# Hybrid encoder: gated mixing, retention, top-k sparse attention, convolutional feed-forward

A Trainium2 kernel in Tile, and a series of changes to it. Each change is traced through the code, then its result is given.

The kernel runs `d["layers"]` layers over nine 128-row tiles, with tile `DEC` holding the decode rows. In each layer TensorE projects through split float32r operands (`mm3`, `proj`), and the results feed a gated branch, indexer scores in `sc[i]`, a retention branch and an attention whose keys are limited by a bias. That bias comes from `search`, which finds a threshold per row bit by bit in `cand`, and from `select`, which turns scores and threshold into 0 or -`BIG`. Python closures (`run`, those in `fills`, `advance`, `work`) fix the order in which instructions are traced. Tracked reads and writes of tiles order the engines, and the slots of each tag, among them the PSUM banks behind `bank`, limit how far work runs ahead.

## The inputs

The reference program's inputs, by name, type and shape:

~~~text
x_prompt: float32 [1, 1024, 1024]
x_sample: float32 [8, 16, 1024]
cache_b_k: float32 [2, 8, 256, 64]
cache_b_v: float32 [2, 8, 256, 64]
cache_b_kidx: float32 [2, 8, 256, 32]
state_ret: float32 [2, 8, 6, 64, 64]
state_ffn_conv: float32 [2, 8, 2, 2816]
w_in: float32 [2, 1024, 2856]
a_ln_g: float32 [2, 256]
a_ln_b: float32 [2, 256]
a_ws: float32 [2, 4, 128, 128]
a_bs: float32 [2, 4, 128]
c_gn_g: float32 [2, 384]
w_out: float32 [2, 1024, 1024]
ln1_g: float32 [2, 1024]
ln1_b: float32 [2, 1024]
w_gate: float32 [2, 1024, 2816]
w_up: float32 [2, 1024, 2816]
conv_w: float32 [2, 3, 2816]
conv_b: float32 [2, 2816]
w_down: float32 [2, 2816, 1024]
ln2_g: float32 [2, 1024]
ln2_b: float32 [2, 1024]
~~~

## The kernel

This version passes the check below. Parts that the changes do not touch are left out, as marked.

~~~python
import math
from contextlib import ExitStack
import numpy as np
import concourse.bass as bass
import concourse.tile as tile
from concourse import mybir
from concourse._compat import with_exitstack
F32 = mybir.dt.float32
F32R = mybir.dt.float32r
BF = mybir.dt.bfloat16
F16 = mybir.dt.float16
I32 = mybir.dt.int32
AF = mybir.ActivationFunctionType
ALU = mybir.AluOpType
AX = mybir.AxisListType
PSUM = bass.MemoryType.PSUM
P = 128
D = 1024
KC = 8
NP = 8
NT = 9
DEC = 4
G1 = [0, 1, 2, 3, 4]
G2 = [5, 6, 7, 8]
NF = 22
DEPTH = 2
SLABP = 150
LOWP = 1500
DECF, DECS, FILL, LAGA = 8, 1, (1, 2, 2), 1
SETS = ((2, 3, 8), (4, 7), (5, 6))
ALPHA = (2 * DEPTH) ** 0.25
EPS = 1e-5
BIG = float(2.0 ** 100)
LOW = -3.0e38
TOPK = 256
TOPK_S = 68
SELT = list(range(2, NP))
FG = [(0, 2), (2, 4), (6, 4), (10, 4), (14, 4), (18, 4)]
def pt(i):
    return i if i < 4 else i + 1
@with_exitstack
def hybrid_encoder(ctx: ExitStack, tc: tile.TileContext, d: dict):
    nc = tc.nc
    ctx.enter_context(nc.allow_low_precision(reason="float32r parts of exact splits"))
    def pool(name, bufs=1, space=None, st=None, right=False):
        kw = dict(name=name, bufs=bufs)
        if space is not None:
            kw["space"] = space
        kw["reuse_waits"] = "tile"
        if right:
            kw["side"] = "right"
        return (st or ctx).enter_context(tc.tile_pool(**kw))
# ... lines 53 to 57 left out
    dramp = ctx.enter_context(tc.tile_pool(name="dramp", bufs=1, space=bass.MemoryType.DRAM))
    ident = cp.tile([P, P], F32, name="ident")
    mhalf = cp.tile([P, 40], F32, name="mhalf")
    nc.vector.memset(mhalf, -0.5)
    tm = cp.tile([P, P], F32, name="tm")
    bm = cp.tile([P, P], F32, name="bm")
    identb = cp.tile([P, P], BF, name="identb")
    xd = dramp.tile([NT, P, D], F32, name="xd")
    def bank(name):
        return ps1.tile([P, 512], F32, tag="ps1", name=name)
    def bcast_rows(ap1d, n):
        return bass.AP(tensor=ap1d.tensor, offset=ap1d.offset, ap=[[0, P], [1, n]])
    def load_slab(src, eng):
        n = src.shape[-1]
        h = slabp.tile([P, 2368], F32R, tag="sh", name="slab_h")[:, :n]
        l = slabp.tile([P, 2368], F32R, tag="sl", name="slab_l")[:, :n]
        for c in range(2):
            s = slice(c * n // 2, (c + 1) * n // 2)
            raw = rawp.tile([P, 1184], F32, tag="raw", name="raw")[:, :n // 2]
# ... lines 77 to 89 left out
    PP, VV, VP = (nc.gpsimd, nc.gpsimd), (nc.vector, nc.vector), (nc.vector, nc.gpsimd)
# ... lines 91 to 104 left out
    def next_slab(src):
        i = next_slab.i
        assert plan[i][0].offset == src.offset and plan[i][0].tensor.name == src.tensor.name
        while len(loaded) < min(len(plan), i + 2):
            loaded.append(load_slab(*plan[len(loaded)]))
        next_slab.i += 1
        out, loaded[i] = loaded[i], None
        return out
    next_slab.i = 0
    late = []
    def run(units, lag=1):
        for a, b in units:
            a()
            late.append(b)
            while len(late) > lag:
                late.pop(0)()
    def flush():
        while late:
            late.pop(0)()
    def mm3(out, lh, ll, rh, rl, first, last):
        nc.tensor.matmul(out, lh, rh, start=first, stop=False)
        nc.tensor.matmul(out, lh, rl, start=False, stop=False)
        nc.tensor.matmul(out, ll, rh, start=False, stop=last)
    def proj(out, xt, h, l, n):
        hv = h.rearrange("p (k n) -> p k n", k=KC)
        lv = l.rearrange("p (k n) -> p k n", k=KC)
        for k in range(KC):
            mm3(out, xt[:, 0, k, :], xt[:, 1, k, :], hv[:, k, :], lv[:, k, :], k == 0, k == KC - 1)
    xg1 = xgp.tile([P, 2, KC, 640], F32R, name="xg1")
    xg2 = xgp.tile([P, 2, KC, 512], F32R, name="xg2")
# ... lines 135 to 139 left out
    def transpose_into(xt, src):
        for c in range(2):
            b = bank("trx")
            bv = b.rearrange("p (k t) -> p k t", k=4)
            for k in range(4):
                nc.tensor.transpose(bv[:, k, :], src[:, (4 * c + k) * P:(4 * c + k + 1) * P], ident)
            put_hl(xt, 4 * c, 4, bv)
    def rstd_of(dst, var):
        n = dst.shape[-1]
        nc.vector.tensor_scalar(dst, var, EPS, None, op0=ALU.add)
        nc.gpsimd.tensor_tensor(dst, dst, mhalf[:dst.shape[0], :n], ALU.pow)
    def row_stats(r, sp):
        st = sp.tile([P, 2, 6], F32, tag="bnst", name="bnst", bufs=2)
        mv = sp.tile([P, 2], F32, tag="bnmv", name="bnmv", bufs=2)
        sc = sp.tile([P, 2], F32, tag="bnsc", name="bnsc", bufs=2)
        for c in range(2):
            nc.vector.bn_stats(st[:, c, :], r[:, c * 512:(c + 1) * 512])
        nc.vector.bn_aggr(mv, st)
        rstd_of(sc[:, 0:1], mv[:, 1:2])
        return mv, sc
    def norm_rows(r, sp):
        mv, sc = row_stats(r, sp)
        nc.vector.scalar_tensor_tensor(sc[:, 1:2], mv[:, 0:1], -1.0, sc[:, 0:1], op0=ALU.mult, op1=ALU.mult)
        nc.scalar.activation(r, r, AF.Identity, bias=sc[:, 1:2], scale=sc[:, 0:1])
    def affine_rows(r, g, b, engs):
        engs[0].tensor_tensor(r, r, g, ALU.mult)
        engs[1].tensor_tensor(r, r, b, ALU.add)
    pending = {}
    st0 = ExitStack()
    ip0 = pool("ip0", 4, st=st0, right=True)
    xins = {}
    def first_load(j, eng):
        xins[j] = ip0.tile([P, D], F32, name="xin")
# ... lines 173 to 193 left out
    for L in range(d["layers"]):
        last_layer = L == d["layers"] - 1
        mixd = dramp.tile([NT, P, 640], F32, name=f"mixd{L}")
# ... lines 197 to 200 left out
        for i in SELT:
            sc[i] = scp.tile([P, P * (i + 1)], F32, name=f"sc{i}")
        sc[8] = scp.tile([P, 384], F32, name="sc8")
        wsc = scp.tile([P, NT, 8], F32, name="wsc")
        cand, cnt, thr, xin_, rej = [], [], [], [], []
        for q, tl in enumerate(SETS):
            n = len(tl)
            cand.append(scp.tile([P, n], I32, name=f"cand{q}"))
            cnt.append(scp.tile([P, n], F32, name=f"cnt{q}"))
            thr.append(scp.tile([P, n], F32, name=f"thr{q}"))
            xin_.append(scp.tile([P, n], I32, name=f"xin{q}"))
            rej.append(scp.tile([P, n], F32, name=f"rej{q}"))
        spare = scp.tile([P, 1024], F32, name="spare")
        junkv = spare[:, 0:512].bitcast(BF)
        junka = spare[:, 512:1024].bitcast(BF)
        thx = [scp.tile([P, len(tl)], F32, name=f"thx{q}") for q, tl in enumerate(SETS)]
        lmg = scp.tile([P, NT], F32, name="lmg")
        need = scp.tile([P, NT], F32, name="need")
        both = scp.tile([P, 512], F32, name="both")
        prel = both[:, 0:256].bitcast(F16)
        eql = both[:, 256:512].bitcast(BF)
        lay_v = ExitStack()
        vp = pool(f"vp{L}", 1, st=lay_v)
        vbuf = vp.tile([P, NT, 256], F32, name="vbuf")
        alg = both[:, 0:256]
        nc.sync.dma_start(alg, bcast_rows(d["a_ln_g"][L], 256))
        alb = both[:, 256:512]
        nc.sync.dma_start(alb, bcast_rows(d["a_ln_b"][L], 256))
        ap_ = pool(f"ap{L}", 2, st=lay_v)
        lay_i = ExitStack()
        ip = pool(f"idx{L}", 2, st=lay_i)
        kis = ip.tile([P, NP, P], F32R, name="kis", bufs=1)
        kflat = kis.rearrange("p i t -> p (i t)")
        kin = ip.tile([P, P], F32R, name="kin", bufs=1)
        tsel = ip.tile([P, P], F32, name="tsel", bufs=1)
        nc.sync.dma_start(tsel, d["c_tsel"])
        mask8 = ip.tile([P, 8], F32, name="mask8", bufs=1)
        nc.sync.dma_start(mask8, d["c_mask8"])
        selw = ip.tile([P, 240], F32, name="selw", bufs=1)
        nc.sync.dma_start(selw, d["c_selw"])
        own = ip.tile([P, P], F32, name="own", bufs=1)
# ... lines 242 to 246 left out
        def a_v(j):
            ready(j)
            if j not in (G1[-1], G2[-1]):
                ready(j + 1)
            pv = bank("pv")
            proj(pv[:, :296], xts[j], *sv, 296)
            nc.scalar.activation(vbuf[:, j, :], pv[:, :256], AF.Gelu_apprx_tanh)
            pk = pv[:, 256:296]
            kif = ip.tile([P, 32], F32, name="kif")
            nc.scalar.copy(kif, pk[:, 0:32])
            nc.sync.dma_start(d["o_ki"][L, j], kif)
            nc.vector.tensor_scalar(wsc[:, j, :], pk[:, 32:40], 1.0 / 16, None, op0=ALU.mult)
            ks = ip.tile([P, 4, 32], F32R, name="ks", bufs=3)
            nc.scalar.copy(ks[:, 0:2, :], pk[:, None, 0:32].to_broadcast([P, 2, 32]))
            nc.vector.tensor_tensor(ks[:, 2:4, :], pk[:, None, 0:32].to_broadcast([P, 2, 32]),
                                    ks[:, 0:2, :].bitcast(F32), ALU.subtract)
            hold["ks", j] = ks
        def a_turn(j):
            ks = hold.pop(("ks", j))
            kt = bank("kt")
            nc.tensor.transpose(kt[:, :P], ks.rearrange("p a e -> p (a e)").bitcast(F32), ident)
            dst = kin if j == DEC else kis[:, j if j < 4 else j - 1, :]
            nc.scalar.copy(dst, kt[:, :P])
        def a_norm(j0, n):
            ng = 4 * n
            vv = vbuf[:, j0:j0 + n, :].rearrange("p j (g e) -> p (j g) e", e=64)
            s1 = ap_.tile([P, 12], F32, name="s1")[:, :ng]
            nc.vector.tensor_reduce(s1, vv, AX.X, ALU.add)
            nc.vector.tensor_scalar(s1, s1, 1.0 / 64, None, op0=ALU.mult)
            nc.vector.tensor_tensor(vv, vv, s1[:, :, None].to_broadcast([P, ng, 64]), ALU.subtract)
            sq = spare[:, 512:1024].rearrange("p (g e) -> p g e", e=64)[:, :ng]
            nc.scalar.activation(sq, vv, AF.Square)
            s2 = ap_.tile([P, 12], F32, name="s2")[:, :ng]
            nc.vector.tensor_reduce(s2, sq, AX.X, ALU.add)
            nc.vector.tensor_scalar(s2, s2, 1.0 / 64, None, op0=ALU.mult)
            rstd_of(s2, s2)
            nc.vector.tensor_tensor(vv, vv, s2[:, :, None].to_broadcast([P, ng, 64]), ALU.mult)
            v3 = vbuf[:, j0:j0 + n, :]
            nc.gpsimd.tensor_tensor(v3, v3, alg[:, None, :].to_broadcast([P, n, 256]), ALU.mult)
            nc.gpsimd.tensor_tensor(v3, v3, alb[:, None, :].to_broadcast([P, n, 256]), ALU.add)
        def idx_proj(j):
            qs = None
            if j >= 2:
                pq = bank("pq")
                proj(pq[:, :256], xts[j], *sq_, 256)
                qs = ip.tile([P, 8, 2, 2, 32], F32R, name="qs", bufs=1)
                pqv = pq[:, :256].rearrange("p (h e) -> p h e", h=8)[:, :, None, :].to_broadcast([P, 8, 2, 32])
                nc.scalar.copy(qs[:, :, :, 0, :], pqv)
                nc.vector.tensor_tensor(qs[:, :, :, 1, :], pqv, qs[:, :, :, 0, :].bitcast(F32), ALU.subtract)
            hold[j] = qs
        def idx_turn(j):
            qs = hold.pop(j)
            if qs is None:
                return
            if j == DEC:
                qT = ip.tile([P, 8, P], F32R, name="qTd", bufs=1)
            else:
                qT = ip.tile([P, 8, P], F32R, name="qT", bufs=2)
            for c in range(2):
                tb = bank("tb")
                tv = tb.rearrange("p (h t) -> p h t", h=4)
                for h in range(4):
                    nc.tensor.transpose(tv[:, h, :], qs[:, 4 * c + h].rearrange("p a b e -> p (a b e)").bitcast(F32), ident)
                if j == DEC:
                    nc.scalar.copy(qT.rearrange("p (b h) t -> p (b h t)", b=8).rearrange("p (b h t) -> p h b t", b=8, h=8)[:, 4 * c:4 * c + 4],
                                   tv.rearrange("p h (b t) -> p h b t", b=8))
                else:
                    nc.scalar.copy(qT[:, 4 * c:4 * c + 4, :], tv)
            qTs[j] = qT
        def halves(w):
            return (1, w) if w <= 512 else (2, w // 2)
        def score(i, h0, h1):
            j = pt(i)
            w = P * (i + 1)
            nh, wh = halves(w)
            for h in range(h0, h1):
                for a in range(nh):
                    s = slice(a * wh, (a + 1) * wh)
                    lg = bank("lgi")
                    nc.tensor.matmul(lg[:, :wh], qTs[j][:, h, :], kflat[:, s], start=True, stop=True)
                    rl = ip.tile([P, 512], F32, name="rl", bufs=3)
                    nc.scalar.activation(rl[:, :wh], lg[:, :wh], AF.Relu)
                    if h == 0:
                        nc.vector.tensor_scalar(sc[i][:, s], rl[:, :wh], wsc[:, j, 0:1], None, op0=ALU.mult)
                    else:
                        nc.vector.scalar_tensor_tensor(sc[i][:, s], rl[:, :wh], wsc[:, j, h:h + 1], sc[i][:, s],
                                                       op0=ALU.mult, op1=ALU.add)
            if h1 == 8:
                nc.vector.memset(sc[i][0:64, w - 64:w], LOW)
        dq = {}
        def decode_weights():
            wm = ip.tile([P, 8, 8], F32, name="wm", bufs=1)
# ... lines 339 to 342 left out
            wm2 = ip.tile([P, 8, 8], F32, name="wm2", bufs=1)
            nc.vector.tensor_tensor(wm2, pw[:, :64].rearrange("p (b h) -> p b h", b=8),
                                    mask8[:, None, :].to_broadcast([P, 8, 8]), ALU.mult)
            wht = ip.tile([P, 8], F32, name="wht", bufs=1)
            nc.vector.tensor_reduce(wht, wm2, AX.X, ALU.add)
            dq["w"] = wht
        def decode_score(b):
            rk = ip.tile([P, 256], F32, name="rk")
            for q in range(4):
                nc.sync.dma_start(rk[32 * q:32 * q + 32], d["ckiT"][L, :, b * 256:(b + 1) * 256])
            kch = ip.tile([P, 256], F32R, name="kch", bufs=1)
            kic = ip.tile([P, 256], F32R, name="kic")
            nc.scalar.copy(kic[0:64], rk[0:64])
            nc.scalar.copy(kch[64:128], rk[64:128])
            nc.gpsimd.tensor_tensor(kic[64:128], rk[64:128], kch[64:128].bitcast(F32), ALU.subtract)
            qT, wht = qTs[DEC], dq["w"]
            lg = bank("lgd")
            nc.tensor.matmul(lg[:, 0:256], qT[:, b, :], kic, start=True, stop=True)
            nc.tensor.matmul(lg[:, 256:384], qT[:, b, :], kin, start=True, stop=True)
            rl = ip.tile([P, 384], F32, name="rld", bufs=1)
            nc.vector.tensor_scalar(rl[:, :384], lg[:, :384], 0.0, wht[:, b:b + 1], op0=ALU.max, op1=ALU.mult)
            dq["rl", b] = rl
        def decode_sum(b):
            if b == 0:
                dq["acc"] = bank("accs")
            acc = dq["acc"]
            nc.tensor.matmul(acc[:, :384], selw[:, 112 - 16 * b:240 - 16 * b], dq.pop(("rl", b))[:, :384], start=b == 0, stop=b == 7)
            if b == 7:
                nc.scalar.copy(sc[8][:, :256], acc[:, :256])
                nc.vector.tensor_tensor(sc[8][:, 256:384], acc[:, 256:384], own, ALU.mult)
                nc.vector.tensor_scalar(own, own, -LOW, LOW, op0=ALU.mult, op1=ALU.add)
                nc.vector.tensor_tensor(sc[8][:, 256:384], sc[8][:, 256:384], own, ALU.add)
        def a_u(j):
            pu = bank("pu")
            proj(pu[:, :256], xts[j], *su, 256)
            u = up.tile([P, 256], F32, name="u")
            nc.scalar.activation(u, pu[:, :256], AF.Gelu_apprx_tanh)
            hold["u", j] = u
        def a_gate(j):
            u = hold.pop(("u", j))
            psg = bank("psg")
            w = 1 if j == DEC else 0
            for g in range(4):
                gs = slice(64 * g, 64 * g + 64)
                nc.tensor.matmul(psg[:, gs], wst[:, w, g, :], vbuf[:, j, gs], start=True, stop=True)
            ma = up.tile([P, 256], F32, name="ma")
            for g in range(4):
                gs = slice(64 * g, 64 * g + 64)
                nc.vector.scalar_tensor_tensor(ma[:, gs], psg[:, gs], ab[:, w, g:g + 1], u[:, gs],
                                               op0=ALU.add, op1=ALU.mult)
            nc.sync.dma_start(mixd[j, :, 0:256], ma)
        def nop():
            pass
        fills = [(pt(i), lambda i=i, h=h: score(i, h, h + 2)) for i in range(2, 8) for h in range(0, 8, 2)]
        def dec_unit(b):
            if b > 0:
                decode_sum(b - 1)
            if b < 8:
                decode_score(b)
        fills.insert(DECF, (DEC, decode_weights))
        for b in range(9):
            fills.insert(DECF + 1 + DECS * b + b, (DEC, lambda b=b: dec_unit(b)))
        def fill(n):
            for _ in range(n):
                k = next((k for k, f in enumerate(fills) if f[0] in qTs), None)
                if k is not None:
                    fills.pop(k)[1]()
        def with_fill(f, n):
            def g():
                f()
                fill(n)
            return g
        def turned(j):
            while any(f[0] == j - 2 for f in fills) and j - 2 in qTs and j - 2 != DEC:
                fill(1)
            idx_turn(j)
        units = []
        for k, j in enumerate(range(NT)):
            units.append((lambda j=j: a_v(j), with_fill(lambda j=j: a_turn(j), FILL[0])))
            if j >= 2:
                units.append((lambda j=j: idx_proj(j), with_fill(lambda j=j: idx_turn(j), FILL[1])))
            if j in (2, 4, 6):
                units.append((lambda: None, lambda j=j: a_norm(j - 2, 2)))
        run(units, LAGA)
        flush()
        a_norm(6, 2)
        a_norm(8, 1)
# ... lines 430 to 432 left out
        wst = up.tile([P, 2, 4, P], F32, name="wst", bufs=1)
        nc.sync.dma_start(wst, d["a_wsT"][L])
        ab = up.tile([P, 2, 4], F32, name="ab", bufs=1)
        nc.sync.dma_start(ab, d["a_bs"][L])
        nc.gpsimd.tensor_tensor(wst[:, 0], wst[:, 0], tm[:, None, :].to_broadcast([P, 4, P]), ALU.mult)
        nc.gpsimd.tensor_tensor(wst[:, 1], wst[:, 1], bm[:, None, :].to_broadcast([P, 4, P]), ALU.mult)
        su = next_slab(d["w_s"][L, 8])
        run([(lambda j=j: a_u(j), with_fill(lambda j=j: a_gate(j), FILL[2])) for j in range(NT)])
        flush()
        fill(len(fills))
        nc.sync.dma_start(d["o_av"][L], vbuf[:, DEC, :])
        lay_i.close()
        lay_v.close()
        lay_u.close()
        def kof(i):
            return TOPK_S if i == 8 else TOPK
        def count_lt(q, c, i):
            w = sc[i].shape[1]
            nc.vector.tensor_scalar(junkv[:, :w], sc[i], cand[q][:, c:c + 1].bitcast(F32), None,
                                    op0=ALU.is_lt, op1=ALU.add, accum_out=cnt[q][:, c:c + 1])
        def sum_sign(dst, q, c, i):
            w = sc[i].shape[1]
            nc.scalar.activation(junka[:, :w], sc[i], AF.Sign, bias=cand[q][:, c:c + 1].bitcast(F32), scale=-1.0,
                                 accum_out=dst)
        def search(q):
            tl = SETS[q]
            signs = q > 0
            nc.vector.memset(cand[q], 0)
            for c, i in enumerate(tl):
                nc.vector.memset(thr[q][:, c:c + 1], float(sc[i].shape[1] - kof(i)))
                if signs:
                    nc.vector.memset(thx[q][:, c:c + 1], float(sc[i].shape[1] - 2 * kof(i)))
            for b in range(31, -1, -1):
                for c, i in enumerate(tl):
                    if not signs or b == 31:
                        count_lt(q, c, i)
                    else:
                        sum_sign(cnt[q][:, c:c + 1], q, c, i)
                nc.vector.tensor_tensor(rej[q], cnt[q], thr[q] if not signs or b == 31 else thx[q], ALU.is_gt)
                if b == 31:
                    nc.vector.tensor_scalar(xin_[q], rej[q], -1.0, None, op0=ALU.mult)
                    nc.vector.tensor_scalar(cand[q], xin_[q], 1 << 30, None, op0=ALU.bitwise_xor)
                else:
                    nc.vector.tensor_scalar(xin_[q], rej[q], float(1 << b), float(1 << (b - 1)) if b else 0.0,
                                            op0=ALU.mult, op1=ALU.add)
                    nc.vector.tensor_tensor(cand[q], cand[q], xin_[q], ALU.bitwise_xor)
                yield
            if signs:
                nc.vector.tensor_copy(xin_[q], cand[q])
                nc.vector.tensor_scalar(cand[q], cand[q], 0x7FFFFFFF, None, op0=ALU.bitwise_and)
                nc.vector.scalar_tensor_tensor(cand[q].bitcast(F32), cand[q].bitcast(F32), 1.25 * 2.0 ** -24, xin_[q].bitcast(F32),
                                               op0=ALU.mult, op1=ALU.add)
                for c, i in enumerate(tl):
                    count_lt(q, c, i)
                nc.vector.tensor_tensor(rej[q], cnt[q], thr[q], ALU.is_gt)
                nc.vector.copy_predicated(cand[q], rej[q].bitcast(I32), xin_[q])
                yield
        bias = {}
        def select(q, c, dst, pre, eq):
            i = SETS[q][c]
            w = sc[i].shape[1]
            T = cand[q][:, c:c + 1].bitcast(F32)
            sum_sign(lmg[:, i:i + 1], q, c, i)
            nc.vector.tensor_scalar(eq, sc[i], T, None, op0=ALU.is_equal)
            nc.vector.tensor_tensor_scan(pre, eq, eq, 0.0, op0=ALU.add, op1=ALU.max)
            nc.vector.tensor_tensor(need[:, i:i + 1], lmg[:, i:i + 1], pre[:, w - 1:w], ALU.add)
            nc.vector.tensor_scalar(need[:, i:i + 1], need[:, i:i + 1], 0.5, kof(i) - 0.5 * w, op0=ALU.mult, op1=ALU.add)
            nc.vector.scalar_tensor_tensor(eq, pre, need[:, i:i + 1], eq, op0=ALU.is_le, op1=ALU.mult)
            nc.vector.scalar_tensor_tensor(eq, sc[i], T, eq, op0=ALU.is_gt, op1=ALU.add)
            nc.vector.tensor_scalar(dst, eq, -1.0, BIG, op0=ALU.add, op1=ALU.mult)
            bias[i] = dst
        def searches():
            gens = [search(q) for q in range(len(SETS))]
            while gens:
                for g in list(gens):
                    if next(g, 0) is not None:
                        gens.remove(g)
                    yield
            for c, i in enumerate(SETS[0]):
                w = sc[i].shape[1]
                select(0, c, sc[i].bitcast(BF)[:, :w], prel[:, :w], eql[:, :w])
                yield
        todo_search = searches()
        n_search = 2 * 33 + 33 + 2 + 3
        def advance():
            advance.due += n_search / 60.0
            while advance.due >= 1.0:
                advance.due -= 1.0
                with tc.high_priority(offset=-LOWP):
                    next(todo_search, 0)
        advance.due = 0.0
        lay_c = ExitStack()
        c1 = pool(f"c1_{L}", 1, st=lay_c)
        cw = pool(f"cw{L}", 2, st=lay_c)
        cosb = c1.tile([P, NT, 32], F32, name="cosb")
        nc.sync.dma_start(cosb, d["c_cos"])
        sinb = c1.tile([P, NT, 2, 32], F32, name="sinb")
        nc.sync.dma_start(sinb, d["c_sin"])
        decp = c1.tile([P, 2, 3, 4], F32, name="decp")
        nc.sync.dma_start(decp, d["c_dec"])
        gch = c1.tile([P, 2, 3], F32, name="gch")
        nc.sync.dma_start(gch, d["c_gch"])
        mask4 = c1.tile([P, 4, P], F32, name="mask4")
        nc.sync.dma_start(mask4, d["c_mask4"])
        m8 = c1.tile([P, 8], F32, name="m8")
        nc.sync.dma_start(m8, d["c_mask8"])
        gng = c1.tile([P, 384], F32, name="gng")
        nc.sync.dma_start(gng, bcast_rows(d["c_gn_g"][L], 384))
        nc.gpsimd.tensor_scalar(gng, gng, 0.5, None, op0=ALU.mult)
        qbd = c1.tile([P, NT, 2, P], F32, name="qbd")
        nc.gpsimd.memset(qbd[0:64, :, 1, :], 0.0)
        nc.gpsimd.memset(qbd[64:128, :, 0, :], 0.0)
        kdT = c1.tile([P, NT, P], F32, name="kdT")
        kd = c1.tile([P, NT, P], F32, name="kd")
        yb = c1.tile([P, NT, P], F32, name="yb")
        sg = c1.tile([P, NT, P], F32, name="sg")
        sqc = c1.tile([P, 5, P], F32, name="sqc")
        qdd = c1.tile([P, 2, P], F32, name="qdd")
        def c_qk(p, j, slab):
# ... lines 552 to 554 left out
            t1 = cw.tile([P, 4, 2, 32], F32, name="t1")
# ... lines 556 to 558 left out
            t2 = cw.tile([P, 4, 2, 32], F32, name="t2")
# ... lines 560 to 565 left out
            qd = cw.tile([P, 2, 64], F32, name="qd", bufs=4)
# ... lines 567 to 573 left out
        def c_turn(p, j, qd_of):
# ... lines 575 to 581 left out
            if j == DEC:
                for h in range(2):
                    dup = cw.tile([P, 2, 64], F32, name="dup")
# ... lines 585 to 588 left out
                    qm = cw.tile([P, 4, P], F32, name="qm")
                    nc.gpsimd.tensor_tensor(qm, qdd[:, h:h + 1, :].to_broadcast([P, 4, P]), mask4, ALU.mult)
                    hold["qm", h] = qm
        def c_vg(p, j, slab, st):
# ... lines 593 to 596 left out
            pm = cw.tile([P, 2, P], F32, name="pm")
# ... lines 598 to 600 left out
            v = cw.tile([P, P], F32, name="vc")
            nc.scalar.copy(v, pv[:, 0:P])
            th = cw.tile([P, P], F32, name="th")
# ... lines 604 to 606 left out
            if j == DEC:
                for h in range(2):
                    vx = cw.tile([P, 8, 64], F32, name="vx")
# ... lines 610 to 612 left out
        def c_out(p, j, st):
            pm, v = st.pop(j)
            py = bank("py")
            R = st.get("R")
            if j != DEC:
# ... lines 618 to 625 left out
                Rn = cw.tile([P, 64], F32, name="Rn")
# ... lines 627 to 632 left out
            else:
# ... lines 634 to 641 left out
                nc.scalar.copy(yb[:, j, :], py[:, :P])
                ru = hold.pop("ru")
                nc.vector.tensor_tensor(ru, pso, ru, ALU.add)
                nc.vector.tensor_scalar(ru, ru, gch[:, 1, p:p + 1], None, op0=ALU.mult)
                nc.sync.dma_start(d["o_ret_s"][L, p], ru)
        def c_norm(p, j0, n):
            yj = yb[:, j0:j0 + n, :]
            sj = sg[:, j0:j0 + n, :]
            yv = yj.rearrange("p j (h e) -> p (j h) e", h=2)
            s1 = cw.tile([P, 10], F32, name="cs1")[:, :2 * n]
            s2 = cw.tile([P, 10], F32, name="cs2")[:, :2 * n]
            sqv = sqc[:, :n, :].rearrange("p j (h e) -> p (j h) e", h=2)
            def mean():
                nc.vector.tensor_reduce(s1, yv, AX.X, ALU.add)
                nc.vector.tensor_scalar(s1, s1, 1.0 / 64, None, op0=ALU.mult)
                nc.gpsimd.tensor_tensor(yv, yv, s1[:, :, None].to_broadcast([P, 2 * n, 64]), ALU.subtract)
            def var():
                nc.scalar.activation(sqv, yv, AF.Square)
                nc.vector.tensor_reduce(s2, sqv, AX.X, ALU.add)
                nc.vector.tensor_scalar(s2, s2, 1.0 / 64, None, op0=ALU.mult)
                rstd_of(s2, s2)
            def scale():
                nc.gpsimd.tensor_tensor(sj, sj, gng[:, None, p * P:(p + 1) * P].to_broadcast([P, n, P]), ALU.mult)
                nc.gpsimd.tensor_tensor(yv, yv, s2[:, :, None].to_broadcast([P, 2 * n, 64]), ALU.mult)
            def gate():
                nc.gpsimd.tensor_tensor(yj, yj, sj, ALU.mult)
                nc.sync.dma_start(mixd[j0:j0 + n, :, 256 + p * P:256 + (p + 1) * P].rearrange("j p e -> p j e"), yj)
            stages.extend([mean, var, scale, gate])
        stages = []
        def tick():
            advance()
            if stages:
                stages.pop(0)()
        for p in range(3):
            slab = next_slab(d["w_s"][L, 2 + 2 * p])
            for h in range(2):
                r0 = cw.tile([P, 4, 64], F32, name="r0")
                nc.sync.dma_start(r0, d["r0s"][L, 2 * p + h])
                hold["r0", h] = r0
            ru = cw.tile([P, 512], F32, name="ru", bufs=1)
# ... lines 682 to 705 left out
        kA = bp.tile([P, NP, P], F32R, name="kA")
        kB = bp.tile([P, NP, P], F32R, name="kB")
        kAf = kA.rearrange("p i t -> p (i t)")
        kBf = kB.rearrange("p i t -> p (i t)")
        vh = bp.tile([P, NT, 64], F32R, name="vh")
        vl = bp.tile([P, NT, 64], F32R, name="vl")
        biash = {i: bp.tile([P, sc[i].shape[1]], BF, name=f"bias{i}") for i in (4, 5, 6, 7)}
        lay_b1 = ExitStack()
        b1 = pool(f"b1_{L}", 2, st=lay_b1, right=True)
        preh = spare[:, 0:512].bitcast(F16)
        with tc.high_priority(offset=-LOWP):
            for q in range(1, len(SETS)):
                for c, i in enumerate(SETS[q]):
                    select(q, c, biash[i], preh[:, :sc[i].shape[1]], biash[i])
        smk = b1.tile([P, 256], BF, name="smk", bufs=1)
        nc.gpsimd.memset(smk, 0.0)
        nc.gpsimd.memset(smk[0:64, 192:256], -BIG)
        rowsel = b1.tile([P, 8, 6, 16], BF, name="rowsel", bufs=1)
        nc.gpsimd.tensor_copy(rowsel, identb.rearrange("p (b t) -> p b t", b=8)[:, :, None, :].to_broadcast([P, 8, 6, 16]))
        kAn = b1.tile([P, P], F32R, name="kAn", bufs=1)
        kBn = b1.tile([P, P], F32R, name="kBn", bufs=1)
        qSd = b1.tile([P, 8, 6, 16], F32R, name="qSd", bufs=1)
        s1 = next_slab(d["w_s"][L, 9])
        s2 = next_slab(d["w_s"][L, 10])
        def b_proj(j, part):
            if part == 0:
                hold["p1", j] = p1 = bank("pb1")
                proj(p1[:, :256], xts[j], *s1, 256)
                return
            p1, p2 = hold.pop(("p1", j)), bank("pb2")
            proj(p2[:, :256], xts[j], *s2, 256)
            kv = b1.tile([P, P], F32, name="kv", bufs=1)
            nc.scalar.copy(kv, p1[:, 0:P])
            nc.sync.dma_start(d["o_k"][L, j], kv[:, 0:64])
            nc.sync.dma_start(d["o_v"][L, j], kv[:, 64:P])
            ks = b1.tile([P, 2, 2, 64], F32R, name="kss", bufs=1)
            nc.scalar.copy(ks[:, 0], kv[:, None, 0:64].to_broadcast([P, 2, 64]))
            nc.vector.tensor_tensor(ks[:, 1], kv[:, None, 0:64].to_broadcast([P, 2, 64]),
                                    ks[:, 0].bitcast(F32), ALU.subtract)
            nc.scalar.copy(vh[:, j], kv[:, 64:P])
            nc.gpsimd.tensor_tensor(vl[:, j], kv[:, 64:P], vh[:, j].bitcast(F32), ALU.subtract)
            qs = b1.tile([P, 6, 2, 64], F32R, name="qss", bufs=1)
            for h0, n, src in ((0, 4, p2[:, 0:256]), (4, 2, p1[:, P:256])):
                sv = src.rearrange("p (h e) -> p h e", e=64)
                nc.scalar.copy(qs[:, h0:h0 + n, 0, :], sv)
                nc.vector.tensor_tensor(qs[:, h0:h0 + n, 1, :], sv, qs[:, h0:h0 + n, 0, :].bitcast(F32), ALU.subtract)
            hold["b", j] = (ks, qs)
        def b_turn(j):
            ks, qs = hold.pop(("b", j))
            kt = bank("kt2")
            for a in range(2):
                nc.tensor.transpose(kt[:, a * P:(a + 1) * P], ks[:, a].rearrange("p b e -> p (b e)").bitcast(F32), ident)
            ii = j if j < 4 else j - 1
            nc.scalar.copy(kAn if j == DEC else kA[:, ii, :], kt[:, 0:P])
            nc.scalar.copy(kBn if j == DEC else kB[:, ii, :], kt[:, P:2 * P])
            for a in range(2):
                tb = bank("tqb")
                tv = tb[:, :384].rearrange("p (h t) -> p h t", h=3)
                for h in range(3):
                    nc.tensor.transpose(tv[:, h, :], qs[:, 3 * a + h].rearrange("p a e -> p (a e)").bitcast(F32), ident)
                if j == DEC:
                    nc.scalar.copy(qSd.rearrange("p b h t -> p h b t")[:, 3 * a:3 * a + 3],
# ... lines 768 to 770 left out
        def look(i, par, wp):
# ... lines 772 to 776 left out
            for hh in range(3):
                h = 2 * hh + par
                pr = wp.tile([P, 512 if i < 4 else 1024], F32, name="pr", bufs=5)
                st = wp.tile([P, 2], F32, name="ast", bufs=6)
                for a in range(nh):
                    s = slice(a * wh, (a + 1) * wh)
                    lg = bank("lg")
                    nc.tensor.matmul(lg[:, :wh], xt[:, h // 3, 5 + h % 3, :], kAf[:, s], start=True, stop=False)
                    nc.tensor.matmul(lg[:, :wh], xt[:, h // 3, 5 + h % 3, :], kBf[:, s], start=False, stop=True)
                    nc.vector.tensor_tensor_reduce(pr[:, s], lg[:, :wh], bi[:, s], -0.125,
                                                   st[:, 0:1] if a else 3.0e38, ALU.add, ALU.min, st[:, 0:1])
                nc.scalar.activation(pr[:, :w], pr[:, :w], AF.Exp, bias=st[:, 0:1], scale=-1.0, accum_out=st[:, 1:2])
                nc.vector.reciprocal(st[:, 1:2], st[:, 1:2])
                nc.gpsimd.tensor_scalar(pr[:, :w], pr[:, :w], st[:, 1:2], 1.0, op0=ALU.mult, op1=ALU.mult)
                ph.append(pr)
            hold["p", i, par] = ph
        def gather(i, par, wp, nb, fill):
            mt = xts[pt(i)]
            ph = hold.pop(("p", i, par))
            po = bank("po")
            hs = slice(64 * par, 64 * par + 64)
            late = []
            for c in range(i + 1):
# ... lines 800 to 803 left out
                pth = wp.tile([P, 384], F32R, name="pth", bufs=nb)
                ptl = wp.tile([P, 384], F32R, name="ptl", bufs=nb)
# ... lines 806 to 819 left out
        def prep_dec(b):
            rk = b1.tile([P, 256], F32, name="rkd")
            for q in range(2):
                nc.sync.dma_start(rk[64 * q:64 * q + 64], d["ckT"][L, :, b, :])
            kh = b1.tile([P, 256], F32R, name="khd")
            kl = b1.tile([P, 256], F32R, name="kld")
            nc.scalar.copy(kh, rk)
            nc.gpsimd.tensor_tensor(kl, rk, kh.bitcast(F32), ALU.subtract)
            hold["kd", b] = (kh, kl)
            if b % 2 == 0:
                cv = b1.tile([P, 2, 2, 64], F32, name="cvd", bufs=1)
                nc.sync.dma_start(cv, d["cv"][L, b:b + 2].rearrange("b p c e -> p b c e"))
                cvh = b1.tile([P, 2, 2, 64], F32R, name="cvh")
                cvl = b1.tile([P, 2, 2, 64], F32R, name="cvl")
                nc.scalar.copy(cvh, cv)
                nc.gpsimd.tensor_tensor(cvl, cv, cvh.bitcast(F32), ALU.subtract)
                for bb in range(2):
                    hold["cv", b + bb] = (cvh[:, bb], cvl[:, bb])
        def look_dec(bq):
            prs = []
            for b in (2 * bq, 2 * bq + 1):
# ... lines 841 to 843 left out
                nc.tensor.matmul(lg[:96, 0:384], rowsel[:, b].rearrange("p h t -> p (h t)"), bias[8],
                                 start=True, stop=False)
                nc.tensor.matmul(lg[:96, 256:384], lhs, kAn, start=False, stop=False)
                nc.tensor.matmul(lg[:96, 256:384], lhs, kBn, start=False, stop=False)
                nc.tensor.matmul(lg[:96, 0:256], lhs, kh, start=False, stop=False)
                nc.tensor.matmul(lg[:96, 0:256], lhs, kl, start=False, stop=True)
                if b < 6:
                    prep_dec(b + 2)
                st = b1.tile([P, 2], F32, name="dst", bufs=4)
                nc.vector.tensor_reduce(st[:96, 0:1], lg[:96, :384], AX.X, ALU.max, negate=True)
                nc.vector.tensor_scalar(st[:96, 0:1], st[:96, 0:1], 0.125, None, op0=ALU.mult)
                pr = b1.tile([P, 512], F32, name="pr", bufs=5)
                nc.scalar.activation(pr[:96, :384], lg[:96, :384], AF.Exp, bias=st[:96, 0:1], scale=0.125, accum_out=st[:96, 1:2])
                nc.vector.reciprocal(st[:96, 1:2], st[:96, 1:2])
                nc.gpsimd.tensor_scalar(pr[:96, :384], pr[:96, :384], st[:96, 1:2], 1.0, op0=ALU.mult, op1=ALU.mult)
                prs.append(pr)
            hold["pd", bq] = prs
        def gather_dec(bq, fill):
            mt = xts[DEC]
            po = bank("pod")
            parts = []
            for pr in hold.pop(("pd", bq)):
# ... lines 866 to 868 left out
                pth = b1.tile([P, 384], F32R, name="pth", bufs=3)
                ptl = b1.tile([P, 384], F32R, name="ptl", bufs=3)
# ... lines 871 to 888 left out
        def mix_rest(j, wp):
            ml = wp.tile([P, 640], F32, name="ml", bufs=1)
# ... lines 891 to 908 left out
        def work(n=1):
            for _ in range(n):
                if steps:
                    steps.pop()()
        units = []
        for i in range(4):
            for par in range(2):
                units.append([lambda i=i, par=par: look(i, par, b1), lambda i=i, par=par: gather(i, par, b1, 3, work)])
            units[-1][1] = lambda f=units[-1][1], j=i: (f(), mix_rest(j, b1))
        dec = [[lambda q=q: look_dec(q), lambda q=q: gather_dec(q, work)] for q in range(4)]
        dec[-1][1] = lambda f=dec[-1][1]: (f(), mix_rest(DEC, b1))
        for q in range(4):
            units.insert(2 + 2 * q, dec[q])
        prep_dec(0)
        prep_dec(1)
        work(4)
        for k, u in enumerate(units):
            run([u])
            if k < 3:
                work()
        flush()
        work(len(steps))
        lay_b1.close()
        lay_s.close()
# ... lines 933 to 935 left out
        for j in G1:
            x1s[j] = xp1.tile([P, D], F32, name=f"x1_{j}")
# ... lines 938 to 945 left out
        bursts = [(s, j) for s in range(4) for j in G1][::-1]
        def fill():
            if bursts:
                s, j = bursts.pop()
                if j == 0:
                    fill.slab = next_slab(d["w_o"][L, s])
                w_out(j, s, fill.slab)
                if s == 3:
                    norm_rows(x1s[j], xp1)
# ... lines 955 to 975 left out
        g1 = lnp.tile([P, D], F32, name="g1")
        nc.sync.dma_start(g1, bcast_rows(d["ln1_g"][L], D))
        b1t = lnp.tile([P, D], F32, name="b1t")
        nc.sync.dma_start(b1t, bcast_rows(d["ln1_b"][L], D))
        for j in G2:
            x1s[j] = xp2.tile([P, D], F32, name=f"x1_{j}")
# ... lines 982 to 1001 left out
        cwt = fp.tile([P, NF, 4], F32, name="cwt")
        nc.sync.dma_start(cwt, d["conv"][L])
        stc = fp.tile([P, NF, 16], F32, name="stc")
        nc.sync.dma_start(stc, d["st_conv"][L])
        tails = fp.tile([P, NF, 16], F32, name="tails")
        tailp = fp.tile([P, NF, 2], F32, name="tailp")
        tail1 = fp.tile([P, NF, 2], F32, name="tail1")
        for gi, grp in enumerate((G1, G2)):
# ... lines 1010 to 1013 left out
            def gate_up(f):
# ... lines 1015 to 1018 left out
                for a in range(2):
# ... lines 1020 to 1026 left out
                    if a == 0:
                        hx = fw.tile([P, 658], F32, name="hx")
                        ct = fw.tile([P, 640], F32, name="ct")
# ... lines 1030 to 1056 left out
                ah = fw.tile([P, 640], F32R, name="ah", bufs=5)
                al = fw.tile([P, 640], F32R, name="al", bufs=5)
# ... lines 1059 to 1067 left out
            def down(g):
# ... lines 1069 to 1082 left out
                for nh, q, j in order:
# ... lines 1084 to 1091 left out
                    cs = slice(512 * nh, 512 * nh + 512)
                    nc.vector.scalar_tensor_tensor(x1s[j][:, cs], x1s[j][:, cs], ALPHA if g == 0 else 1.0, po,
                                                   op0=ALU.mult, op1=ALU.add)
                    if final and nh == 1:
                        norm2(j)
            def norm2(j):
                r = x1s[j]
                if last_layer and j == NT - 1:
                    mv, s2 = row_stats(r, fw)
                    halves = (slice(0, 512), slice(512, 1024))
                    for cs in halves:
                        nc.vector.scalar_tensor_tensor(r[:, cs], r[:, cs], mv[:, 0:1], g2[:, cs], op0=ALU.subtract, op1=ALU.mult)
                    for cs in halves:
                        nc.vector.scalar_tensor_tensor(r[:, cs], r[:, cs], s2[:, 0:1], b2[:, cs], op0=ALU.mult, op1=ALU.add)
                        (nc.sync if cs.start == 0 else nc.scalar).dma_start(d["o_y"][j][:, cs], r[:, cs])
                    return
                norm_rows(r, fw)
                affine_rows(r, g2, b2, NORM2[j])
                if last_layer:
                    nc.sync.dma_start(d["o_y"][j], r)
                else:
                    nc.sync.dma_start(xd[j], x1s[j])
                    pending[j] = lambda j=j, t=x1s[j]: transpose_into(xts[j], t)
            def last_rows():
                tb = bank("trt")
                nc.tensor.transpose(tb[:44, :P], tailp.rearrange("p f w -> p (f w)"), ident)
                trow = fw.tile([P, P], F32, name="trow")
                nc.scalar.copy(trow[:44], tb[:44, :P])
                nc.sync.dma_start(d["o_conv_p"][L], trow[:44])
                for c in range(3):
# ... lines 1122 to 1124 left out
                    trow = fw.tile([P, P], F32, name="trow")
# ... lines 1126 to 1128 left out
            for g, (f0, nf) in enumerate(FG):
# ... lines 1130 to 1132 left out
                if g == 0 and gi == 0:
# ... lines 1134 to 1139 left out
                    g2 = fl.tile([P, D], F32, name="g2")
                    nc.sync.dma_start(g2, bcast_rows(d["ln2_g"][L], D))
                    b2 = fl.tile([P, D], F32, name="b2")
# ... lines 1143 to 1197 left out
_A, _UV = 0, 256
_ORDER = [0, 1, 2, 3, 8, 4, 5, 6, 7]
def _pack(inp, layers=DEPTH):
# ... lines 1201 to 1226 left out
    wsd = np.tile(f["a_ws"][:, :, :16, :16], (1, 1, 8, 8)).transpose(0, 3, 1, 2)
    a["a_wsT"] = np.stack([ws, wsd], 2)
    bt = f["a_bs"].transpose(0, 2, 1)
    bd = np.tile(f["a_bs"][:, :, :16], (1, 1, 8)).transpose(0, 2, 1)
# ... lines 1231 to 1245 left out
_OUTS = {
# ... lines 1247 to 1266 left out
def _build(arrays, layers=DEPTH):
# ... lines 1268 to 1270 left out
    for k, v in arrays.items():
        d[k] = nc.dram_tensor(k, v.shape, mybir.dt.from_np(v.dtype), kind="ExternalInput").ap()
    for k, s in _OUTS.items():
        d[k] = nc.dram_tensor(k, s, F32, kind="ExternalOutput").ap()
# ... lines 1275 to 1284 left out
~~~

## The check

Each version is built for the chip and then run in the instruction-level simulator with its race detector on. The run must end, and the outputs must be finite and agree with the reference within bounds. A version can fail by a data race (a PSUM bank conflict among them), a semaphore race, a deadlock, NaN or inf, wrong values, a read of memory that it has not written, or a refusal by the build. The simulator fills memory that was never written with NaN and refuses most reads of bytes that still belong to an earlier tile. Tile gives a tile its slot at its first write; tiles of one tag take their slots in the order in which the code first writes them, while other ready work may be reordered; a deadlock over slots is found when the kernel is built.

## Change 1, to the kernel above

~~~diff
--- before.py
+++ after.py
@@ -26,7 +26,6 @@
 DEPTH = 2
 SLABP = 150
 LOWP = 1500
-DECF, DECS, FILL, LAGA = 8, 1, (1, 2, 2), 1
 SETS = ((2, 3, 8), (4, 7), (5, 6))
 ALPHA = (2 * DEPTH) ** 0.25
 EPS = 1e-5
@@ -148,7 +147,7 @@
         n = dst.shape[-1]
         nc.vector.tensor_scalar(dst, var, EPS, None, op0=ALU.add)
         nc.gpsimd.tensor_tensor(dst, dst, mhalf[:dst.shape[0], :n], ALU.pow)
-    def row_stats(r, sp):
+    def norm_rows(r, sp):
         st = sp.tile([P, 2, 6], F32, tag="bnst", name="bnst", bufs=2)
         mv = sp.tile([P, 2], F32, tag="bnmv", name="bnmv", bufs=2)
         sc = sp.tile([P, 2], F32, tag="bnsc", name="bnsc", bufs=2)
@@ -156,9 +155,6 @@
             nc.vector.bn_stats(st[:, c, :], r[:, c * 512:(c + 1) * 512])
         nc.vector.bn_aggr(mv, st)
         rstd_of(sc[:, 0:1], mv[:, 1:2])
-        return mv, sc
-    def norm_rows(r, sp):
-        mv, sc = row_stats(r, sp)
         nc.vector.scalar_tensor_tensor(sc[:, 1:2], mv[:, 0:1], -1.0, sc[:, 0:1], op0=ALU.mult, op1=ALU.mult)
         nc.scalar.activation(r, r, AF.Identity, bias=sc[:, 1:2], scale=sc[:, 0:1])
     def affine_rows(r, g, b, engs):
@@ -393,40 +389,32 @@
             nc.sync.dma_start(mixd[j, :, 0:256], ma)
         def nop():
             pass
-        fills = [(pt(i), lambda i=i, h=h: score(i, h, h + 2)) for i in range(2, 8) for h in range(0, 8, 2)]
-        def dec_unit(b):
-            if b > 0:
-                decode_sum(b - 1)
-            if b < 8:
-                decode_score(b)
-        fills.insert(DECF, (DEC, decode_weights))
+        fills = [lambda i=i, h=h: score(i, h, h + 2) for i in range(2, 8) for h in range(0, 8, 2)]
+        fills.insert(1, decode_weights)
         for b in range(9):
-            fills.insert(DECF + 1 + DECS * b + b, (DEC, lambda b=b: dec_unit(b)))
-        def fill(n):
-            for _ in range(n):
-                k = next((k for k, f in enumerate(fills) if f[0] in qTs), None)
-                if k is not None:
-                    fills.pop(k)[1]()
+            def dec_unit(b=b):
+                if b > 0:
+                    decode_sum(b - 1)
+                if b < 8:
+                    decode_score(b)
+            fills.insert(3 + 2 * b, dec_unit)
+        fills.reverse()
         def with_fill(f, n):
             def g():
                 f()
-                fill(n)
+                for _ in range(n):
+                    if fills:
+                        fills.pop()()
             return g
-        def turned(j):
-            while any(f[0] == j - 2 for f in fills) and j - 2 in qTs and j - 2 != DEC:
-                fill(1)
-            idx_turn(j)
-        units = []
-        for k, j in enumerate(range(NT)):
-            units.append((lambda j=j: a_v(j), with_fill(lambda j=j: a_turn(j), FILL[0])))
-            if j >= 2:
-                units.append((lambda j=j: idx_proj(j), with_fill(lambda j=j: idx_turn(j), FILL[1])))
-            if j in (2, 4, 6):
-                units.append((lambda: None, lambda j=j: a_norm(j - 2, 2)))
-        run(units, LAGA)
-        flush()
-        a_norm(6, 2)
-        a_norm(8, 1)
+        run([(lambda j=j: a_v(j), lambda j=j: a_turn(j)) for j in G1], 2)
+        run([(lambda j=j: idx_proj(j), lambda j=j: idx_turn(j)) for j in G1[2:]])
+        a_norm(0, 2)
+        a_norm(2, 2)
+        a_norm(4, 1)
+        run([(lambda j=j: a_v(j), with_fill(lambda j=j: a_turn(j), 2)) for j in G2], 2)
+        run([(lambda j=j: idx_proj(j), with_fill(lambda j=j: idx_turn(j), 2)) for j in G2])
+        a_norm(5, 2)
+        a_norm(7, 2)
         st0.close()
         lay_u = ExitStack()
         up = pool(f"up{L}", 2, st=lay_u, right=True)
@@ -437,9 +425,10 @@
         nc.gpsimd.tensor_tensor(wst[:, 0], wst[:, 0], tm[:, None, :].to_broadcast([P, 4, P]), ALU.mult)
         nc.gpsimd.tensor_tensor(wst[:, 1], wst[:, 1], bm[:, None, :].to_broadcast([P, 4, P]), ALU.mult)
         su = next_slab(d["w_s"][L, 8])
-        run([(lambda j=j: a_u(j), with_fill(lambda j=j: a_gate(j), FILL[2])) for j in range(NT)])
+        run([(lambda j=j: a_u(j), with_fill(lambda j=j: a_gate(j), 2)) for j in range(NT)])
         flush()
-        fill(len(fills))
+        while fills:
+            fills.pop()()
         nc.sync.dma_start(d["o_av"][L], vbuf[:, DEC, :])
         lay_i.close()
         lay_v.close()
@@ -1095,20 +1084,10 @@
                     if final and nh == 1:
                         norm2(j)
             def norm2(j):
-                r = x1s[j]
-                if last_layer and j == NT - 1:
-                    mv, s2 = row_stats(r, fw)
-                    halves = (slice(0, 512), slice(512, 1024))
-                    for cs in halves:
-                        nc.vector.scalar_tensor_tensor(r[:, cs], r[:, cs], mv[:, 0:1], g2[:, cs], op0=ALU.subtract, op1=ALU.mult)
-                    for cs in halves:
-                        nc.vector.scalar_tensor_tensor(r[:, cs], r[:, cs], s2[:, 0:1], b2[:, cs], op0=ALU.mult, op1=ALU.add)
-                        (nc.sync if cs.start == 0 else nc.scalar).dma_start(d["o_y"][j][:, cs], r[:, cs])
-                    return
-                norm_rows(r, fw)
-                affine_rows(r, g2, b2, NORM2[j])
+                norm_rows(x1s[j], fw)
+                affine_rows(x1s[j], g2, b2, NORM2[j])
                 if last_layer:
-                    nc.sync.dma_start(d["o_y"][j], r)
+                    nc.sync.dma_start(d["o_y"][j], x1s[j])
                 else:
                     nc.sync.dma_start(xd[j], x1s[j])
                     pending[j] = lambda j=j, t=x1s[j]: transpose_into(xts[j], t)
~~~

The change runs `a_v` and `idx_proj` in separate passes over `G1` and `G2`, pops `fills` in a fixed order, and gives the last tile the common `norm2` path. Two things are to be checked: whether each popped fill finds its `qTs` entry and `kis` columns already produced, and whether the two `qT` slots can be released although some `score` calls follow later `idx_turn` calls.

`late` drops `a_turn(0)` to `a_turn(4)` and `idx_turn(2)` to `idx_turn(4)` before `a_turn(5)`, the first closure with fills. The turns of 5 to 8 pop eight of the 34 fills, ending at `dec_unit(2)`; these need `qTs[2]`, `qTs[DEC]`, `kin` and three `kis` tiles. `idx_turn(5)` to `idx_turn(8)` pop eight more, which add `qTs[3]` and a fourth `kis` tile, both produced by then. `score(4, 0, 2)`, the first user of `qTs[5]`, comes with `a_gate(0)`. By then `a_turn(8)` has filled `kis`, so each fill finds its inputs.

`qT` is first written for j = 2, 3, 5, 6, 7, 8 in two slots. All of `score(2, ...)` precedes `idx_turn(5)`. The copies of tile 6 wait for `score(3, 6, 8)`, traced after `idx_turn(8)`. Waiting copies of 6, 7 and 8 hold two `tb` banks each and `accs` holds one, so one of the eight `ps1` slots still circulates. `score(3, ...)` needs no further bank. It frees a slot for 6, `score(4, ...)` one for 7 and `score(5, ...)` one for 8; no wait closes a circle.

Verdict: it passes the check.

Result: the version passed the check.

## Change 2, to the kernel above

~~~diff
--- before.py
+++ after.py
@@ -217,8 +217,8 @@
         lmg = scp.tile([P, NT], F32, name="lmg")
         need = scp.tile([P, NT], F32, name="need")
         both = scp.tile([P, 512], F32, name="both")
-        prel = both[:, 0:256].bitcast(F16)
-        eql = both[:, 256:512].bitcast(BF)
+        pres = spare[:, 0:512].bitcast(F16)
+        eqs = both.bitcast(BF)
         lay_v = ExitStack()
         vp = pool(f"vp{L}", 1, st=lay_v)
         vbuf = vp.tile([P, NT, 256], F32, name="vbuf")
@@ -488,9 +488,10 @@
                 nc.vector.copy_predicated(cand[q], rej[q].bitcast(I32), xin_[q])
                 yield
         bias = {}
-        def select(q, c, dst, pre, eq):
+        def select(q, c):
             i = SETS[q][c]
             w = sc[i].shape[1]
+            pre, eq, dst = pres[:, :w], eqs[:, :w], sc[i].bitcast(BF)[:, :w]
             T = cand[q][:, c:c + 1].bitcast(F32)
             sum_sign(lmg[:, i:i + 1], q, c, i)
             nc.vector.tensor_scalar(eq, sc[i], T, None, op0=ALU.is_equal)
@@ -501,19 +502,20 @@
             nc.vector.scalar_tensor_tensor(eq, sc[i], T, eq, op0=ALU.is_gt, op1=ALU.add)
             nc.vector.tensor_scalar(dst, eq, -1.0, BIG, op0=ALU.add, op1=ALU.mult)
             bias[i] = dst
+        def chain(q):
+            yield from search(q)
+            for c in range(len(SETS[q])):
+                select(q, c)
+                yield
         def searches():
-            gens = [search(q) for q in range(len(SETS))]
+            gens = [chain(q) for q in range(len(SETS))]
             while gens:
                 for g in list(gens):
                     if next(g, 0) is not None:
                         gens.remove(g)
                     yield
-            for c, i in enumerate(SETS[0]):
-                w = sc[i].shape[1]
-                select(0, c, sc[i].bitcast(BF)[:, :w], prel[:, :w], eql[:, :w])
-                yield
         todo_search = searches()
-        n_search = 2 * 33 + 33 + 2 + 3
+        n_search = 3 * 33 + 2 + 7
         def advance():
             advance.due += n_search / 60.0
             while advance.due >= 1.0:
@@ -712,11 +714,9 @@
         biash = {i: bp.tile([P, sc[i].shape[1]], BF, name=f"bias{i}") for i in (4, 5, 6, 7)}
         lay_b1 = ExitStack()
         b1 = pool(f"b1_{L}", 2, st=lay_b1, right=True)
-        preh = spare[:, 0:512].bitcast(F16)
-        with tc.high_priority(offset=-LOWP):
-            for q in range(1, len(SETS)):
-                for c, i in enumerate(SETS[q]):
-                    select(q, c, biash[i], preh[:, :sc[i].shape[1]], biash[i])
+        for i in (4, 5, 6, 7):
+            nc.vector.tensor_copy(biash[i], bias[i])
+            bias[i] = biash[i]
         smk = b1.tile([P, 256], BF, name="smk", bufs=1)
         nc.gpsimd.memset(smk, 0.0)
         nc.gpsimd.memset(smk[0:64, 192:256], -BIG)
~~~

Every selection now runs inside `chain`, using `pres` and `eqs` as scratch and writing over `sc[i]`, and tiles 4 to 7 are copied into `biash` afterwards. Two things are to be checked: whether each `select` has finished reading `sc[i]` as scores before `dst` overwrites it, and whether `pres` and `eqs` keep their contents through a `select` while other chains use `junkv`.

Each tile index stands in one entry of `SETS`, and `yield from search(q)` ends before that chain's first `select`, so every search read of `sc[i]` is traced earlier. Inside `select` the scores are read by `sum_sign`, `ALU.is_equal` and `ALU.is_gt`; the write to `dst` is last. The ScalarE read is ordered by data too: `sum_sign` writes `lmg`, `need` reads it, `eq` reads `need` and `dst` reads `eq`. No score is lost before use.

`pres` is `spare[:, 0:512]`, the bytes of `junkv`, and `eqs` is all of `both`; each holds 1024 two-byte elements, tile 7's width. `select` has no `yield`, so another chain's `count_lt` is traced entirely before or after it, and one traced after it depends on the reads of `pre`. `sum_sign` writes the disjoint `junka`, and no search step touches `both`.

The chains take 36 calls each, 108, matching `n_search`. The kernel above matched 104 steps with 104 and reached its last, `bias[8]`, so the copies into `biash` find all four entries.

Verdict: it passes the check.

Result: the version passed the check.

## Change 3, on top of change 1

~~~diff
--- before.py
+++ after.py
@@ -504,11 +504,10 @@
         todo_search = searches()
         n_search = 2 * 33 + 33 + 2 + 3
         def advance():
-            advance.due += n_search / 60.0
+            advance.due += n_search / 30.0
             while advance.due >= 1.0:
                 advance.due -= 1.0
-                with tc.high_priority(offset=-LOWP):
-                    next(todo_search, 0)
+                next(todo_search, 0)
         advance.due = 0.0
         lay_c = ExitStack()
         c1 = pool(f"c1_{L}", 1, st=lay_c)
~~~

The change advances `todo_search` at twice the rate per tick and traces its steps at normal priority instead of `LOWP`. Two things are to be checked: whether every search step is ordered by its dependencies on `sc`, `cand`, `spare` and `both` rather than by priority, and whether calls of `advance` after `todo_search` is exhausted leave `cand` and `bias` complete and unchanged.

`while fills` empties the score closures before `todo_search` is created, so every write of scores into `sc` is traced first. In `search`, `cnt[q]` comes from `cand[q]`, `rej[q]` from `cnt[q]`, `xin_[q]` from `rej[q]`, and `cand[q]` from `xin_[q]`: a chain of tracked reads and writes. The searches of different q share only `junkv` and `junka`, two halves of `spare`, whose rewrites are tracked. `prel` and `eql` are halves of `both`, 512 elements each, which covers tile 3. No step calls `tile` or `bank`, and the tiles that steps write first, such as `cand[q]` and `need`, each have a slot of their own in `scp`, so no step competes for a slot. `tc.high_priority` supplied none of these edges.

The generators make 33, 34 and 34 steps plus three selections, 104, equal to `n_search`. The version it starts from reached the last, which sets the `bias[8]` used in `look_dec`; 104/30 per tick instead of 104/60 reaches it sooner. Afterwards `next(todo_search, 0)` returns 0 and traces nothing. No `search(q)` writes another's `cand`, and `select` only reads it, so `cand` and `bias` stay as finished.

Verdict: it passes the check.

Result: the version passed the check.
